# A change to a kernel

A Trainium2 kernel in raw Bass for eight cores. Each change is traced through the code before it is run; then its result is given, and at the end why.

## The inputs

From the reference program:

~~~python
D_MODEL = 1024
BATCH = 2
SEQ = 8192
DEPTH = 1
ATTN_HEADS = 8
HEAD_DIM = 64
ATTN_W = ATTN_HEADS * HEAD_DIM
MOBA_BLOCK = 256
MOBA_TOPK = 3
Q_CHUNK = 64
POOL_GROUPS = 4
POOL_GROUP_W = 128
POOL_W = POOL_GROUPS * POOL_GROUP_W
POOL_WINDOWS = (2, 4, 8, 16)
NUM_BUCKETS = 32
MAX_DISTANCE = 128
D_FF = 2816
CONV_W = 3
EPS = 1e-6
IN_W = 3 * ATTN_W + POOL_W + 2 * D_MODEL
def setup_inputs(seed: int = 0) -> dict:
    key = jax.random.key(seed)
    ks = jax.random.split(key, 20)
    L, D = DEPTH, D_MODEL
    nrm = lambda k, shape, s: jax.random.normal(k, shape, jnp.float32) * s
    return {
        "x": nrm(ks[0], (BATCH, SEQ, D), 1.0),
        "c": nrm(ks[1], (BATCH, D), 1.0),
        "ada_w": nrm(ks[2], (L, D, 6 * D), 0.1 * D ** -0.5),
        "ada_b": nrm(ks[3], (L, 6 * D), 0.02),
        "norm1_g": 1.0 + nrm(ks[4], (L, D), 0.05),
        "w_in": nrm(ks[5], (L, D, IN_W), D ** -0.5),
        "q_norm_g": 1.0 + nrm(ks[6], (L, HEAD_DIM), 0.05),
        "k_norm_g": 1.0 + nrm(ks[7], (L, HEAD_DIM), 0.05),
        "rel_bias": nrm(ks[8], (NUM_BUCKETS, ATTN_HEADS), 0.5),
        "pool_w": nrm(ks[9], (L, POOL_GROUPS, POOL_GROUP_W, POOL_GROUP_W), POOL_GROUP_W ** -0.5),
        "pool_scale": 1.0 + nrm(ks[10], (L, POOL_W), 0.1),
        "w_branch_attn": nrm(ks[11], (L, ATTN_W, D), ATTN_W ** -0.5),
        "w_branch_pool": nrm(ks[12], (L, POOL_W, D), POOL_W ** -0.5),
        "w_out": nrm(ks[13], (L, D, D), D ** -0.5),
        "norm2_g": 1.0 + nrm(ks[14], (L, D), 0.05),
        "w_up": nrm(ks[15], (L, D, 2 * D_FF), D ** -0.5),
        "conv_w": nrm(ks[16], (L, CONV_W, 2 * D_FF), CONV_W ** -0.5),
        "conv_b": nrm(ks[17], (L, 2 * D_FF), 0.02),
        "w_down": nrm(ks[18], (L, D_FF, D), D_FF ** -0.5),
    }
~~~

## The kernel

This version passes the check below. Parts that the changes do not touch are left out, as marked.

~~~python
import numpy as np
import ml_dtypes
from contextlib import ExitStack
import concourse.bass as bass
import concourse.mybir as mybir
from concourse.bass_utils import run_bass_kernel_spmd
F32 = mybir.dt.float32
BF16 = mybir.dt.bfloat16
AF = mybir.ActivationFunctionType
ALU = mybir.AluOpType
AX = mybir.AxisListType
ENGS = ['sync', 'scalar', 'vector', 'gpsimd', 'tensor']
NEG = -30000.0
EPS = 1e-6
NOWN = 16
NHT = 16
SCHED_PHASES = [True, True, True, True, True, True]
QT = NOWN * 128 + NHT
QP = QT + 112
class Op:
    __slots__ = ('eng', 'fn', 'deps', 'flag', 'val', 'sem', 'is_dma', 'dur', 'fin', 'mode', 'force', 'slack', 'bg')
class Prog:
    def __init__(self, nc, stack):
# ... lines 24 to 27 left out
        for e in ['scalar', 'vector', 'gpsimd', 'tensor']:
            self.esem[e] = stack.enter_context(nc.semaphore('es_' + e))
# ... lines 30 to 35 left out
        self.cur_slack = 0.0
        self.extra = None
    def _conf(self, key):
        name, slot = key if isinstance(key, tuple) else (key, None)
        st = self.state.setdefault(name, {})
        if slot is None:
            return name, slot, list(st.keys())
        ks = []
        if slot in st:
            ks.append(slot)
        if None in st:
            ks.append(None)
        return name, slot, ks
    def op(self, eng, fn, reads=(), writes=(), dma=None, dur=0.3, mode=None):
        o = Op()
        o.dur = dur
        o.fin = None
        o.mode = mode
        o.force = None
        o.slack = self.cur_slack
        o.bg = False
        o.eng = eng
        o.fn = fn
        o.deps = []
        o.flag = False
        o.val = None
        o.sem = None
        o.is_dma = dma is not None
        deps = o.deps
        if self.extra is not None:
            deps.append(self.extra)
        for key in reads:
            name, slot, ks = self._conf(key)
            st = self.state[name]
            for k in ks:
                w = st[k][0]
                if w is not None:
                    deps.append(w)
        for key in writes:
            name, slot, ks = self._conf(key)
            st = self.state[name]
            for k in ks:
                w, rd = st[k]
                if w is not None:
                    deps.append(w)
                deps.extend(rd)
        for key in reads:
            name, slot = key if isinstance(key, tuple) else (key, None)
            st = self.state[name]
            if slot not in st:
                st[slot] = [None, []]
            st[slot][1].append(o)
        for key in writes:
            name, slot = key if isinstance(key, tuple) else (key, None)
            st = self.state[name]
            if slot is None:
                st.clear()
            st[slot] = [o, []]
        if dma is not None:
            if dma not in self.dsem:
                self.dsem[dma] = [self.stack.enter_context(self.nc.semaphore('ds_' + dma)), 0, None]
            d = self.dsem[dma]
            if d[2] is not None:
                deps.append(d[2])
            d[1] += 16
            d[2] = o
            o.sem = d[0]
            o.val = d[1]
        self.ops.append(o)
        self.last = o
        return o
    def schedule(self, W=48, LAT=0.35):
        pend = {e: [] for e in ENGS}
# ... lines 109 to 116 left out
        while remaining:
            best = None
            for e in ENGS:
# ... lines 120 to 125 left out
                for o in w:
                    ready = te
                    ok = True
                    sl = o.slack
                    for d in o.deps:
                        f = d.fin
                        if f is None:
                            ok = False
                            break
                        f += (LAT if (d.eng != e or d.is_dma) else 0.15) + sl
                        if f > ready:
                            ready = f
                    if ok and e == 'tensor' and o.mode != pemode[0]:
                        ready = max(ready, te + 0.4)
                    if ok and o.bg:
                        ready = max(ready, te) + 0.25
                    if ok and (best is None or ready < best[0] - 1e-9):
# ... lines 143 to 158 left out
        self.sim_time = max(tnow.values())
    def emit(self, final=False):
        nc = self.nc
        if SCHED_PHASES[self.phase_idx]:
# ... lines 163 to 232 left out
def build_nc():
    nc = bass.Bass("TRN2", target_bir_lowering=False)
    din = lambda n, s, d=F32: nc.dram_tensor(n, list(s), d, kind="ExternalInput").ap()
# ... lines 236 to 244 left out
    traw_d = din("traw", [128, 8, 640])
# ... lines 246 to 258 left out
    wba_d = din("wba", [512, 1024])
# ... lines 260 to 263 left out
    convb_d = din("convb", [128, 44])
    wdown_d = din("wdown", [2816, 1024])
    shiftm_d = din("shiftm", [128, 64])
    out_d = nc.dram_tensor("out", [2048, 1024], F32, kind="ExternalOutput").ap()
    KS = nc.dram_tensor("KS", [8, 64, 8192], BF16, kind="Internal").ap()
    VS = nc.dram_tensor("VS", [8, 128, 64 * 64], BF16, kind="Internal").ap()
    QS = nc.dram_tensor("QS", [8, 64, QT], BF16, kind="Internal").ap()
    SGS = nc.dram_tensor("SGS", [16, 128, QT], BF16, kind="Internal").ap()
    X1S = nc.dram_tensor("X1S", [NOWN, 128, 1024], F32, kind="Internal").ap()
    ARENA_KB = 206
    with ExitStack() as st:
        arena = st.enter_context(nc.sbuf_tensor("arena", [128, ARENA_KB * 256], F32))
        psum = st.enter_context(nc.psum_tensor("psum", [128, 4096], F32))
        a32 = arena
        a16 = arena.bitcast(BF16)
        ps16 = psum.bitcast(BF16)
        P = Prog(nc, st)
        class Alloc:
            def __init__(self, base_kb, limit_kb):
                self.off = int(base_kb * 1024)
                self.limit = int(limit_kb * 1024)
            def __call__(self, shape, dt, parts=128):
                n = 1
                for s in shape:
# ... lines 288 to 299 left out
                return v
        def bank(i, n=512, parts=128, off=0):
            return psum[0:parts, i * 512 + off: i * 512 + off + n]
        def bank16(i, n=1024, parts=128):
            return ps16[0:parts, i * 1024: i * 1024 + n]
        def fs(ap):
            n = 1
            for d in ap.shape[1:]:
                n *= d
            return n
        def rk(n):
            return 32 if n <= 32 else (64 if n <= 64 else 128)
        def edur(eng, n):
            if eng == 'scalar':
                return 0.15 + n / 1150.0
            if eng == 'vector':
                return 0.16 + n / 950.0
            return 0.25 + n / 450.0
        def MM(out, lhsT, rhs, start, stop, R, W):
            d = max(0.07, 0.01 + fs(rhs) / 2350.0)
            if lhsT.dtype == F32:
                d *= 4
            P.op('tensor', lambda e: e.matmul(out, lhsT=lhsT, rhs=rhs, start=start, stop=stop), R, W, dur=d,
                 mode=(rk(lhsT.shape[0]), rk(fs(lhsT)), lhsT.dtype == F32, False))
        def TR(out, in_, ident, R, W):
            P.op('tensor', lambda e: e.transpose(out, in_, ident), R, W, dur=(0.42 if in_.dtype == F32 else 0.12),
                 mode=(rk(in_.shape[0]), rk(fs(in_)), in_.dtype == F32, True))
        def ACT(out, in_, func, R, W, **kw):
            P.op('scalar', lambda e: e.activation(out=out, in_=in_, func=func, **kw), R, W,
                 dur=edur('scalar', fs(in_)) + (0.1 if 'accum_out' in kw else 0.0))
        def DMA(q, out, in_, R, W, sem):
            nb = fs(out) * out.shape[0] * (4 if out.dtype == F32 else 2)
            P.op(q, lambda e: e.dma_start(out=out, in_=in_), R, W, dma=sem, dur=2.0 + nb / 120000.0)
        def TT(eng, out, in0, in1, op, R, W):
            P.op(eng, lambda e: e.tensor_tensor(out=out, in0=in0, in1=in1, op=op), R, W, dur=edur(eng, fs(out)))
        def TS(eng, out, in0, s1, s2, op0, op1, R, W):
            if op1 is None:
                P.op(eng, lambda e: e.tensor_scalar(out=out, in0=in0, scalar1=s1, scalar2=None, op0=op0), R, W,
                     dur=edur(eng, fs(out)))
            else:
                P.op(eng, lambda e: e.tensor_scalar(out=out, in0=in0, scalar1=s1, scalar2=s2, op0=op0, op1=op1), R, W,
                     dur=edur(eng, fs(out)))
        def STT(out, in0, scalar, in1, op0, op1, R, W):
            P.op('vector', lambda e: e.scalar_tensor_tensor(out=out, in0=in0, scalar=scalar, in1=in1, op0=op0, op1=op1), R, W,
                 dur=edur('vector', fs(out)))
        def CP(eng, out, in_, R, W):
            if eng == 'scalar':
                P.op('scalar', lambda e: e.copy(out, in_), R, W, dur=edur(eng, fs(out)))
            else:
                P.op(eng, lambda e: e.tensor_copy(out, in_), R, W, dur=edur(eng, fs(out)))
        def MEMSET(eng, ap, val, W):
            P.op(eng, lambda e: e.memset(ap, val), (), W, dur=edur(eng, fs(ap)))
        def RECIP(out, in_, R, W):
            P.op('vector', lambda e: e.reciprocal(out, in_), R, W, dur=0.08 + 8 * fs(out) / 900.0)
        crr = [0]
        def CDMA(out, in_, W, cast=False):
            crr[0] += 1
            q = 'gpsimd' if cast else 'sync'
            DMA(q, out, in_, (), W, ('cg%d' if cast else 'cs%d') % (crr[0] % 4))
        G = Alloc(0, 34)
# ... lines 360 to 362 left out
        ident_bf = G([128], BF16)
# ... lines 364 to 373 left out
        PA = Alloc(34, 52)
        p_own = PA([NOWN, 512], BF16)
        p_halo = PA([2, 512], BF16)
        attnT = Alloc(52, 85)([8, QT], BF16, parts=64)
        h2T = Alloc(173.5, 206)([8, QT], BF16)
        kmeanT = G([8, 32], BF16)
        T0 = Alloc(52, 200)
        cT = T0([8], F32)
        cact = T0([8], F32)
# ... lines 383 to 459 left out
        def zbank():
            zrr[0] += 1
            return 1 + (zrr[0] % 3)
        def own(wt):
            return wt < 64 and wt % 8 >= 6
        def hT_of(wt):
            if not own(wt):
                return hTs[wt % 2], ('hTs', wt % 2)
            gp, tl = (wt // 8) % 2, wt % 8 - 6
            return hTg[gp][:, :, tl * 128:(tl + 1) * 128], ('hTg%d' % gp, tl)
# ... lines 470 to 489 left out
        def headnorm(zb, dst, dkey, smk, sm):
            ACT(sq, bank(zb), AF.Square, [('ps', zb)], ['sq'])
            P.op('vector', lambda e: e.tensor_reduce(out=sm, in_=sq.rearrange("p (h d) -> p h d", d=64),
                                                      axis=AX.X, op=ALU.add), ['sq'], [smk])
            ACT(sm, sm, AF.Sqrt, [smk], [smk], scale=1.0 / 64.0, bias=epsb)
            RECIP(sm, sm, [smk], [smk])
            TT('vector', dst.rearrange("p (h d) -> p h d", d=64), bank(zb).rearrange("p (h d) -> p h d", d=64),
               sm.unsqueeze(2).to_broadcast([128, 8, 64]), ALU.mult, [('ps', zb), smk], [dkey])
# ... lines 498 to 599 left out
        ACT(kmp, kms, AF.Copy, ['kms', 'gk256'], ['kmp'], scale=gk256)
        kmT4 = kmeanT[0:64].rearrange("p (hp two) b -> p hp two b", two=2)
        DMA('sync', kmT4[:, :, 0, :], kmp[0:64], ['kmp'], [('kmeanT', 0)], 'kmt')
        DMA('sync', kmT4[:, :, 1, :], kmp[64:128], ['kmp'], [('kmeanT', 1)], 'kmt')
        P.emit()
        T2 = Alloc(85, 206)
        Kaug = [T2([8192], BF16, parts=96) for _ in range(2)]
        Vaug = [T2([64, 128], BF16) for _ in range(2)]
        Vld = T2([64 * 64], BF16)
        Qaug = [T2([QP], BF16, parts=96) for _ in range(2)]
        Ttab = T2([8, 640], F32)
        cmask = T2([640], F32)
        rb31 = T2([8], F32)
        validb = T2([17, 32], F32)
        notown = T2([17, 32], BF16)
        shiftm = T2([64], F32)
        gm = T2([17], F32)
        sc_off = T2.off
        PT = [T2([4, 256], BF16) for _ in range(3)]
        tmpS = T2([4, 256], F32)
        sc_end = T2.off
        GA_ = Alloc(sc_off / 1024.0, sc_end / 1024.0)
        gA = GA_([17, 32], F32)
        gB = GA_([17, 32], F32)
        gE = GA_([17, 32], F32)
        Mf = GA_([17, 96], BF16)
        SCK = [('PT', 0), ('PT', 1), ('PT', 2), 'tmpS']
        Osb = [T2([256], F32) for _ in range(2)]
        CDMA(Ttab, traw_d, ['Ttab'])
        CDMA(cmask, cmask_d, ['cmask'])
        CDMA(rb31, rb31_d, ['rb31'])
        CDMA(validb, validb_d, ['validb'])
        CDMA(notown, notown_d, ['notown'])
        CDMA(shiftm, shiftm_d, ['shiftm'])
        for i in range(2):
            CDMA(Kaug[i][64:96], onehot_d, [('Kaug1h', i)])
            MEMSET('gpsimd', Vaug[i][:, :, 64:128], 1.0, [('Vaug1', i)])
            MEMSET('gpsimd', Qaug[i][0:64, QT:QP], 0.0, [('Qaugz', i)])
        hbias = T2([8, 2, 2], F32)
        for h in range(8):
            STT(Ttab[:, h, :], Ttab[:, h, :], rb31[:, h:h + 1], cmask, ALU.subtract, ALU.add,
                ['Ttab', 'rb31', 'cmask'], ['Ttab'])
        for ktl in range(2):
            CP('vector', hbias[:, :, ktl, :], Ttab[:, :, 382 - 128 * ktl: 384 - 128 * ktl], ['Ttab'], ['hbias'])
        srr = [0]
        prr = [0]
        orr = [0]
        mrr = [0]
        def p2_loads(h):
            hbuf = h % 2
            DMA('sync', Kaug[hbuf][0:64], KS[h], ['KS'], [('Kaug', hbuf)], 'ka%d' % hbuf)
            DMA('sync', Vld, VS[h], ['VS'], ['Vld'], 'vld')
            vl3 = Vld.rearrange("p (t d) -> p t d", d=64)
            for qd in range(4):
                CP('vector', Vaug[hbuf][:, qd * 16:(qd + 1) * 16, 0:64], vl3[:, qd * 16:(qd + 1) * 16, :],
                   ['Vld'], [('Vaug', hbuf)])
            DMA('sync', Qaug[hbuf][0:64, 0:QT], QS[h], ['QS'], [('Qaug', hbuf)], 'qa%d' % hbuf)
        def p2_gate_all(h):
            hbuf = h % 2
            nt = 17
            gps = psum[:, 0:nt * 32].rearrange("p (t n) -> p t n", n=32)
            gk = [('ps', 0), ('ps', 1)]
            for ti in range(nt):
                MM(gps[:, ti, :], Qaug[hbuf][0:64, ti * 128:(ti + 1) * 128], kmeanT[0:64, h, :], True, True,
                   [('Qaug', hbuf), ('Qaugz', hbuf), 'kmeanT'], [('ps', ti // 16)])
            m = gm
            mb = m.unsqueeze(2).to_broadcast([128, nt, 32])
            def rmax(src):
                P.op('vector', lambda e: e.tensor_reduce(out=m, in_=src, axis=AX.X, op=ALU.max), SCK, ['gm'],
                     dur=0.15 + nt * 32 / 900.0)
            MEMSET('vector', Mf, 0.0, SCK)
            TT('vector', gA, gps, validb, ALU.add, gk + ['validb'], SCK)
            rmax(gA)
            TT('vector', gE, gA, mb, ALU.is_equal, ['gm'], SCK)
            STT(gB, gE, -2e30, gA, ALU.mult, ALU.add, [], SCK)
            rmax(gB)
            TT('vector', gE, gB, mb, ALU.is_equal, ['gm'], SCK)
            STT(gB, gE, -2e30, gB, ALU.mult, ALU.add, [], SCK)
            rmax(gB)
            TS('vector', m, m, -1e29, None, ALU.max, None, ['gm'], ['gm'])
            TT('vector', gE, gA, mb, ALU.is_ge, ['gm'], SCK)
            TS('vector', gE, gE, 1.0, -NEG, ALU.subtract, ALU.mult, [], SCK)
            TT('vector', Mf[:, :, 64:96], gE, notown, ALU.mult, ['notown'], SCK)
            for ti in range(nt):
                bk = 2 + ti // 8
                TR(ps16[0:96, bk * 1024 + (ti % 8) * 128: bk * 1024 + (ti % 8 + 1) * 128], Mf[:, ti, :], ident_bf,
                   SCK + ['ident_bf'], [('ps', bk)])
            for bk in range(2, 5):
                t_lo, t_hi = (bk - 2) * 8, min(nt, (bk - 1) * 8)
                if t_lo >= nt:
                    continue
                n_ = (t_hi - t_lo) * 128
                CP('vector', Qaug[hbuf][64:96, t_lo * 128: t_hi * 128], ps16[64:96, bk * 1024: bk * 1024 + n_],
                   [('ps', bk)], [('Qmask', hbuf)])
        pending_fin = []
        def p2_halo(h, oi):
            hbuf = h % 2
            Ops = bank(6, 16)
            Kk = [('Kaug', hbuf), ('Kaug1h', hbuf)]
            sp = srr[0] % 3
            srr[0] += 1
            sf = psum[:, sp * 1024: sp * 1024 + 992]
            for kt_ in range(62):
                MM(sf[:, kt_ * 16:(kt_ + 1) * 16], Kaug[hbuf][0:96, kt_ * 128:(kt_ + 1) * 128],
                   Qaug[hbuf][0:96, 2048:2064], True, True,
                   Kk + [('Qaug', hbuf), ('Qmask', hbuf)], [('ps', 2 * sp + kt_ // 32)])
            sk = [('ps', 2 * sp), ('ps', 2 * sp + 1)]
            for sl in range(8):
                v = sf.rearrange("p (k q) -> p k q", q=16)[:, 8 * sl + 4:8 * sl + 6, 2 * sl:2 * sl + 2]
                TT('vector', v, v, hbias[:, h, :, :], ALU.add, sk + ['hbias'], sk)
            pi = prr[0] % 3
            prr[0] += 1
            pf = PT[pi].rearrange("p k q -> p (k q)")
            ACT(pf[:, 0:992], sf, AF.Exp, sk, [('PT', pi)])
            for kt_ in range(62):
                MM(Ops, Vaug[hbuf][:, kt_, :], pf[:, kt_ * 16:(kt_ + 1) * 16], kt_ == 0, kt_ == 61,
                   [('Vaug', hbuf), ('Vaug1', hbuf), ('PT', pi)], [('ps', 6)])
        def p2_chunk(h, ci, hooks):
            hbuf = h % 2
            oi = orr[0] % 2
            orr[0] += 1
            ob = 6
            if ci == 8:
                nq, qc0 = 16, 2048
            else:
                b, nq, q0, qc0 = 4 * ci + 3, 256, 0, ci * 256
            Ops = bank(ob, nq)
            Kk = [('Kaug', hbuf), ('Kaug1h', hbuf)]
            if ci == 8:
                p2_halo(h, oi)
                for gi in sorted(hooks):
                    for fnc in hooks[gi]:
                        fnc(P.last)
            far = list(range(0, b - 1)) if ci < 8 else []
            fgroups = [far[i:i + 2] for i in range(0, len(far), 2)]
            groups = [(fgroups[0], False), ([b - 1, b], True)] + [(g, False) for g in fgroups[1:]] if ci < 8 else []
            npv = sum(2 * len(g) for g, _ in groups)
            pvc = 0
            for gi, (grp, near) in enumerate(groups):
                sp = srr[0] % 3
                srr[0] += 1
                sv = psum[:, sp * 1024:(sp + 1) * 1024].rearrange("p (k q) -> p k q", q=256)
                skeys = [('ps', 2 * sp + i) for i in range(len(grp))]
                for i, n in enumerate(grp):
                    for ktl in range(2):
                        kt_ = 2 * n + ktl
                        MM(sv[:, 2 * i + ktl, 0:nq], Kaug[hbuf][0:96, kt_ * 128:(kt_ + 1) * 128],
                           Qaug[hbuf][0:96, qc0:qc0 + nq], True, True,
                           Kk + [('Qaug', hbuf), ('Qmask', hbuf)], [('ps', 2 * sp + i)])
                pi = prr[0] % 3
                prr[0] += 1
                nk = 2 * len(grp)
                if near:
                    for i, n in enumerate(grp):
                        for ktl in range(2):
                            j0 = q0 + (128 if n == b else 384) - 128 * ktl
                            TT('vector', tmpS[:, 2 * i + ktl, 0:nq], sv[:, 2 * i + ktl, 0:nq],
                               Ttab[:, h, j0:j0 + nq], ALU.add, [('ps', 2 * sp + i), 'Ttab'], ['tmpS'])
                    ACT(PT[pi][:, 0:nk, 0:nq], tmpS[:, 0:nk, 0:nq], AF.Exp, ['tmpS'], [('PT', pi)])
                else:
                    ACT(PT[pi][:, 0:nk, 0:nq], sv[:, 0:nk, 0:nq], AF.Exp, skeys, [('PT', pi)])
                for i, n in enumerate(grp):
                    for ktl in range(2):
                        kt_ = 2 * n + ktl
                        MM(Ops, Vaug[hbuf][:, kt_, :], PT[pi][:, 2 * i + ktl, 0:nq], pvc == 0,
                           pvc == npv - 1, [('Vaug', hbuf), ('Vaug1', hbuf), ('PT', pi)], [('ps', ob)])
                        pvc += 1
                if gi in hooks:
                    for fnc in hooks[gi]:
                        fnc(P.last)
            CP('vector', Osb[oi][:, 0:nq], Ops, [('ps', ob)], [('Osb', oi)])
            def fin1(anchor):
                RECIP(Osb[oi][64:128, 0:nq], Osb[oi][64:128, 0:nq], [('Osb', oi)], [('Osb', oi)])
            def fin2(anchor):
                shp = psum[0:64, 7 * 512: 7 * 512 + nq]
                P.extra = anchor
                P.cur_slack = 1.0
                MM(shp, shiftm, Osb[oi][:, 0:nq], True, True, [('Osb', oi), 'shiftm'], [('ps', 7)])
                P.extra = None
                TT('vector', attnT[0:64, h, qc0:qc0 + nq], Osb[oi][0:64, 0:nq], shp, ALU.mult,
                   [('Osb', oi), ('ps', 7)], [('attnT', h)])
                P.cur_slack = 0.0
            pending_fin.append((fin1, fin2))
        p2_loads(0)
        p2_gate_all(0)
        p2_loads(1)
        for h in range(8):
            for ci in range(9):
                hooks = {}
                if pending_fin:
                    f1, f2 = pending_fin.pop(0)
                    hooks.setdefault(1, []).append(f1)
                    hooks.setdefault(min(5, 2 * ci + 1), []).append(f2)
                p2_chunk(h, ci, hooks)
            if h + 1 < 8:
                p2_gate_all(h + 1)
            if h + 2 < 8:
                p2_loads(h + 2)
        while pending_fin:
            f1, f2 = pending_fin.pop(0)
            f1(None)
            f2(None)
        P.emit()
        T3 = Alloc(85, 173.5)
        Wba = T3([8, 1024], BF16, parts=64)
        Wbp = T3([4, 1024], BF16)
        poolw = T3([4, 128], BF16)
        Wout = T3([8, 1024], BF16)
        Am = T3([16, 128], BF16)
        AH = T3([20, 128], BF16)
        AHH = T3([4, 8], BF16)
# ... lines 811 to 817 left out
        xo = T3([1024], F32)
        x1t = T3([1024], F32)
        tmp3 = T3([1024], F32)
        h2b = T3([1024], BF16)
        junk3 = T3([1024], BF16)
        small3 = T3([16], F32)
        CDMA(Wba, wba_d.rearrange("(h d) c -> d h c", d=64), ['Wba'], cast=True)
        CDMA(Wbp, wbp_d.rearrange("(g p) c -> p g c", p=128), ['Wbp'], cast=True)
        CDMA(poolw, poolw_d, ['poolw'], cast=True)
        CDMA(Wout, wout_d.rearrange("(k p) c -> p k c", p=128), ['Wout'], cast=True)
        CDMA(Am, amat_d, ['Am'])
        CDMA(AH, ah_d, ['AH'])
# ... lines 830 to 832 left out
        def warm(n):
            anchor = P.last
            for _ in range(n):
                P.extra = anchor
                MM(bank(1), Wout[:, 0, 0:128], Wout[:, 1, 0:512], True, True, ['Wout'], [('ps', 1)])
                P.last.bg = True
            P.extra = None
        xorr = [0]
        for (tf, ntl) in chunks:
            halo = tf == 16
            N = 16 if halo else ntl * 128
# ... lines 844 to 868 left out
            for mt in range(8):
                si = mt % 2
                DMA('sync', sgc[si][:, 0, 0:N], SGS[mt, :, tok0:tok0 + N], (), [('sgc', si)], 'sgc%d' % si)
                DMA('sync', sgc[si][:, 1, 0:N], SGS[8 + mt, :, tok0:tok0 + N], (), [('sgc', si)], 'sgc%d' % si)
                ba, bp = 2 + (mt % 2), 4 + (mt % 2)
                for hh in range(8):
                    MM(bank(ba, N), Wba[0:64, hh, mt * 128:(mt + 1) * 128], attnT[0:64, hh, tok0:tok0 + N],
                       hh == 0, hh == 7, ['Wba', 'attnT'], [('ps', ba)])
                for g in range(4):
                    MM(bank(bp, N), Wbp[:, g, mt * 128:(mt + 1) * 128], pool2T[:, g, 0:N], g == 0, g == 3,
                       ['Wbp', 'pool2T'], [('ps', bp)])
                TT('vector', t1[:, 0:N], bank(ba, N), sgc[si][:, 0, 0:N], ALU.mult, [('ps', ba), ('sgc', si)], ['t1'])
                TT('vector', t2[:, 0:N], bank(bp, N), sgc[si][:, 1, 0:N], ALU.mult, [('ps', bp), ('sgc', si)], ['t2'])
                TT('vector', mergedT[:, mt, 0:N], t1[:, 0:N], t2[:, 0:N], ALU.add, ['t1', 't2'], [('mergedT', mt)])
                warm(3)
# ... lines 884 to 964 left out
        for ti in range(NOWN):
# ... lines 966 to 976 left out
        P.emit(final=True)
    return nc
def _t5_bucket_np(d):
    n = np.maximum(d, 0)
    nf = np.maximum(n, 1).astype(np.float32)
    large = 16 + (np.log(nf / np.float32(16)) / np.float32(np.log(128 / 16)) * np.float32(16)).astype(np.int32)
    large = np.minimum(large, 31)
    return np.where(n < 16, n, large)
_NC_CACHE = {}
def kernel(x, c, ada_w, ada_b, norm1_g, w_in, q_norm_g, k_norm_g, rel_bias, pool_w,
# ... lines 987 to 992 left out
    w_branch_attn = f(w_branch_attn)[0]; w_branch_pool = f(w_branch_pool)[0]; w_out = f(w_out)[0]
    norm2_g = f(norm2_g)[0]; w_up = f(w_up)[0]; conv_w = f(conv_w)[0]; conv_b = f(conv_b)[0]; w_down = f(w_down)[0]
    if 'nc' not in _NC_CACHE:
        _NC_CACHE['nc'] = build_nc()
    nc = _NC_CACHE['nc']
    kl = np.arange(128)[:, None]
    jj = np.arange(640)[None, :]
    dd = jj - 128 - kl
    bidx = _t5_bucket_np(dd)
    traw = np.zeros((128, 8, 640), np.float32)
    for h in range(8):
        traw[:, h, :] = np.where(dd >= 0, rel_bias[bidx, h], 0.0)
    cmask = np.where(dd >= 0, 0.0, NEG).astype(np.float32)
    rb31 = np.ascontiguousarray(np.broadcast_to(rel_bias[31][None, :], (128, 8))).astype(np.float32)
    onehot = np.zeros((32, 8192), np.float32)
    for n in range(32):
        onehot[n, n * 256:(n + 1) * 256] = 1.0
    onehot = onehot.astype(ml_dtypes.bfloat16)
    shiftm = np.zeros((128, 64), np.float32)
    shiftm[64 + np.arange(64), np.arange(64)] = 1.0
    wins = [2, 4, 8, 16]
    tp = np.arange(128)[:, None]
    tt = np.arange(128)[None, :]
    A_std = np.zeros((128, 16, 128), np.float32)
    for g, w in enumerate(wins):
        cur = np.where((tt - tp >= 0) & (tt - tp < w), 1.0 / w, 0.0) - (tp == tt)
        prev = np.where((tt + 128 - tp) < w, 1.0 / w, 0.0)
# ... lines 1020 to 1030 left out
    common = {
# ... lines 1032 to 1040 left out
        "wdown": w_down, "shiftm": shiftm,
    }
    A_prev = A_std[96:128, 4:8, :]
    AH = np.zeros((128, 20, 128), np.float32)
    AHH = np.zeros((128, 4, 8), np.float32)
# ... lines 1046 to 1057 left out
    for core in range(8):
# ... lines 1059 to 1069 left out
        for ti in range(16):
# ... lines 1071 to 1093 left out
    for core in range(8):
# ... lines 1095 to 1099 left out
~~~

## The check

Each version is built for the chip and then run in the instruction-level simulator with its race detector on. The run must end, and the outputs must be finite and agree with the reference within bounds. A version can fail by a data race, a semaphore race, a deadlock, NaN or inf, wrong values, a read of memory that it has not written, or a refusal by the build. The simulator fills memory that was never written with NaN and refuses most reads of bytes that still belong to an earlier tile.

## Change 1, to the kernel above

~~~diff
--- before.py
+++ after.py
@@ -132,7 +132,7 @@
                         if f is None:
                             ok = False
                             break
-                        f += (LAT if (d.eng != e or d.is_dma) else 0.15) + sl
+                        f += (LAT if (d.eng != e or d.is_dma) else (0.0 if e == 'tensor' else 0.15)) + sl
                         if f > ready:
                             ready = f
                     if ok and e == 'tensor' and o.mode != pemode[0]:
@@ -263,7 +263,6 @@
     convw_d = din("convw", [128, 3, 44])
     convb_d = din("convb", [128, 44])
     wdown_d = din("wdown", [2816, 1024])
-    shiftm_d = din("shiftm", [128, 64])
     out_d = nc.dram_tensor("out", [2048, 1024], F32, kind="ExternalOutput").ap()
     KS = nc.dram_tensor("KS", [8, 64, 8192], BF16, kind="Internal").ap()
     VS = nc.dram_tensor("VS", [8, 128, 64 * 64], BF16, kind="Internal").ap()
@@ -374,7 +373,7 @@
         PA = Alloc(34, 52)
         p_own = PA([NOWN, 512], BF16)
         p_halo = PA([2, 512], BF16)
-        attnT = Alloc(52, 85)([8, QT], BF16, parts=64)
+        attnT = Alloc(52, 69)([4, QT], BF16)
         h2T = Alloc(173.5, 206)([8, QT], BF16)
         kmeanT = G([8, 32], BF16)
         T0 = Alloc(52, 200)
@@ -602,206 +601,194 @@
         DMA('sync', kmT4[:, :, 0, :], kmp[0:64], ['kmp'], [('kmeanT', 0)], 'kmt')
         DMA('sync', kmT4[:, :, 1, :], kmp[64:128], ['kmp'], [('kmeanT', 1)], 'kmt')
         P.emit()
-        T2 = Alloc(85, 206)
+        T2 = Alloc(69, 206)
         Kaug = [T2([8192], BF16, parts=96) for _ in range(2)]
         Vaug = [T2([64, 128], BF16) for _ in range(2)]
         Vld = T2([64 * 64], BF16)
         Qaug = [T2([QP], BF16, parts=96) for _ in range(2)]
-        Ttab = T2([8, 640], F32)
+        Tnear = T2([8, 640], F32)
         cmask = T2([640], F32)
         rb31 = T2([8], F32)
         validb = T2([17, 32], F32)
         notown = T2([17, 32], BF16)
-        shiftm = T2([64], F32)
         gm = T2([17], F32)
-        sc_off = T2.off
-        PT = [T2([4, 256], BF16) for _ in range(3)]
-        tmpS = T2([4, 256], F32)
-        sc_end = T2.off
-        GA_ = Alloc(sc_off / 1024.0, sc_end / 1024.0)
-        gA = GA_([17, 32], F32)
-        gB = GA_([17, 32], F32)
-        gE = GA_([17, 32], F32)
-        Mf = GA_([17, 96], BF16)
-        SCK = [('PT', 0), ('PT', 1), ('PT', 2), 'tmpS']
-        Osb = [T2([256], F32) for _ in range(2)]
-        CDMA(Ttab, traw_d, ['Ttab'])
+        PT = [T2([6, 256], BF16) for _ in range(3)]
+        gA = T2([17, 32], F32)
+        gB = T2([17, 32], F32)
+        gE = T2([17, 32], F32)
+        Mf = T2([17, 96], BF16)
+        Rden = [T2([256], F32) for _ in range(2)]
+        CDMA(Tnear, traw_d, ['Tnear'])
         CDMA(cmask, cmask_d, ['cmask'])
         CDMA(rb31, rb31_d, ['rb31'])
         CDMA(validb, validb_d, ['validb'])
         CDMA(notown, notown_d, ['notown'])
-        CDMA(shiftm, shiftm_d, ['shiftm'])
         for i in range(2):
             CDMA(Kaug[i][64:96], onehot_d, [('Kaug1h', i)])
-            MEMSET('gpsimd', Vaug[i][:, :, 64:128], 1.0, [('Vaug1', i)])
+            MEMSET('gpsimd', Vaug[i][:, :, 64 - 64 * i:128 - 64 * i], 1.0, [('Vaug1', i)])
             MEMSET('gpsimd', Qaug[i][0:64, QT:QP], 0.0, [('Qaugz', i)])
-        hbias = T2([8, 2, 2], F32)
+        MEMSET('gpsimd', Mf, 0.0, ['Mf'])
         for h in range(8):
-            STT(Ttab[:, h, :], Ttab[:, h, :], rb31[:, h:h + 1], cmask, ALU.subtract, ALU.add,
-                ['Ttab', 'rb31', 'cmask'], ['Ttab'])
-        for ktl in range(2):
-            CP('vector', hbias[:, :, ktl, :], Ttab[:, :, 382 - 128 * ktl: 384 - 128 * ktl], ['Ttab'], ['hbias'])
-        srr = [0]
-        prr = [0]
-        orr = [0]
-        mrr = [0]
+            STT(Tnear[:, h, :], Tnear[:, h, :], rb31[:, h:h + 1], cmask, ALU.subtract, ALU.add,
+                ['Tnear', 'rb31', 'cmask'], ['Tnear'])
         def p2_loads(h):
             hbuf = h % 2
+            vo = 64 * hbuf
+            DMA('sync', Qaug[hbuf][0:64, 0:QT], QS[h], ['QS'], [('Qaug', hbuf)], 'qa%d' % hbuf)
             DMA('sync', Kaug[hbuf][0:64], KS[h], ['KS'], [('Kaug', hbuf)], 'ka%d' % hbuf)
             DMA('sync', Vld, VS[h], ['VS'], ['Vld'], 'vld')
             vl3 = Vld.rearrange("p (t d) -> p t d", d=64)
             for qd in range(4):
-                CP('vector', Vaug[hbuf][:, qd * 16:(qd + 1) * 16, 0:64], vl3[:, qd * 16:(qd + 1) * 16, :],
+                CP('gpsimd', Vaug[hbuf][:, qd * 16:(qd + 1) * 16, vo:vo + 64], vl3[:, qd * 16:(qd + 1) * 16, :],
                    ['Vld'], [('Vaug', hbuf)])
-            DMA('sync', Qaug[hbuf][0:64, 0:QT], QS[h], ['QS'], [('Qaug', hbuf)], 'qa%d' % hbuf)
-        def p2_gate_all(h):
+        def p2_gate(h):
             hbuf = h % 2
-            nt = 17
-            gps = psum[:, 0:nt * 32].rearrange("p (t n) -> p t n", n=32)
-            gk = [('ps', 0), ('ps', 1)]
-            for ti in range(nt):
-                MM(gps[:, ti, :], Qaug[hbuf][0:64, ti * 128:(ti + 1) * 128], kmeanT[0:64, h, :], True, True,
-                   [('Qaug', hbuf), ('Qaugz', hbuf), 'kmeanT'], [('ps', ti // 16)])
-            m = gm
-            mb = m.unsqueeze(2).to_broadcast([128, nt, 32])
-            def rmax(src):
-                P.op('vector', lambda e: e.tensor_reduce(out=m, in_=src, axis=AX.X, op=ALU.max), SCK, ['gm'],
-                     dur=0.15 + nt * 32 / 900.0)
-            MEMSET('vector', Mf, 0.0, SCK)
-            TT('vector', gA, gps, validb, ALU.add, gk + ['validb'], SCK)
-            rmax(gA)
-            TT('vector', gE, gA, mb, ALU.is_equal, ['gm'], SCK)
-            STT(gB, gE, -2e30, gA, ALU.mult, ALU.add, [], SCK)
-            rmax(gB)
-            TT('vector', gE, gB, mb, ALU.is_equal, ['gm'], SCK)
-            STT(gB, gE, -2e30, gB, ALU.mult, ALU.add, [], SCK)
-            rmax(gB)
-            TS('vector', m, m, -1e29, None, ALU.max, None, ['gm'], ['gm'])
-            TT('vector', gE, gA, mb, ALU.is_ge, ['gm'], SCK)
-            TS('vector', gE, gE, 1.0, -NEG, ALU.subtract, ALU.mult, [], SCK)
-            TT('vector', Mf[:, :, 64:96], gE, notown, ALU.mult, ['notown'], SCK)
-            for ti in range(nt):
-                bk = 2 + ti // 8
-                TR(ps16[0:96, bk * 1024 + (ti % 8) * 128: bk * 1024 + (ti % 8 + 1) * 128], Mf[:, ti, :], ident_bf,
-                   SCK + ['ident_bf'], [('ps', bk)])
-            for bk in range(2, 5):
-                t_lo, t_hi = (bk - 2) * 8, min(nt, (bk - 1) * 8)
-                if t_lo >= nt:
-                    continue
-                n_ = (t_hi - t_lo) * 128
-                CP('vector', Qaug[hbuf][64:96, t_lo * 128: t_hi * 128], ps16[64:96, bk * 1024: bk * 1024 + n_],
-                   [('ps', bk)], [('Qmask', hbuf)])
-        pending_fin = []
-        def p2_halo(h, oi):
+            gps = psum[:, 7 * 512: 8 * 512].rearrange("p (t n) -> p t n", n=32)
+            mb = gm.unsqueeze(2).to_broadcast([128, 17, 32])
+            steps = []
+            def gmm(ti, o):
+                MM(o, Qaug[hbuf][0:64, ti * 128:(ti + 1) * 128], kmeanT[0:64, h, :], True, True,
+                   [('Qaug', hbuf), ('Qaugz', hbuf), 'kmeanT'], [('ps', 7)])
+            def s1():
+                for ti in range(16):
+                    gmm(ti, gps[:, ti, :])
+                TT('vector', gA[:, 0:16, :], gps, validb[:, 0:16, :], ALU.add, [('ps', 7), 'validb'], ['gA'])
+            def s2():
+                gmm(16, gps[:, 0, :])
+                TT('vector', gA[:, 16, :], gps[:, 0, :], validb[:, 16, :], ALU.add, [('ps', 7), 'validb'], ['gA'])
+            def rmax(src, key):
+                P.op('vector', lambda e: e.tensor_reduce(out=gm, in_=src, axis=AX.X, op=ALU.max), [key], ['gm'],
+                     dur=0.15 + 17 * 32 / 900.0)
+            def s3():
+                rmax(gA, 'gA')
+                TT('vector', gE, gA, mb, ALU.is_equal, ['gA', 'gm'], ['gE'])
+            def s4():
+                STT(gB, gE, -2e30, gA, ALU.mult, ALU.add, ['gE', 'gA'], ['gB'])
+                rmax(gB, 'gB')
+            def s5():
+                TT('vector', gE, gB, mb, ALU.is_equal, ['gB', 'gm'], ['gE'])
+                STT(gB, gE, -2e30, gB, ALU.mult, ALU.add, ['gE', 'gB'], ['gB'])
+            def s6():
+                rmax(gB, 'gB')
+                TS('vector', gm, gm, -1e29, None, ALU.max, None, ['gm'], ['gm'])
+            def s7():
+                TT('vector', gE, gA, mb, ALU.is_ge, ['gA', 'gm'], ['gE'])
+                TS('vector', gE, gE, 1.0, -NEG, ALU.subtract, ALU.mult, ['gE'], ['gE'])
+            def s8():
+                TT('vector', Mf[:, :, 64:96], gE, notown, ALU.mult, ['gE', 'notown'], ['Mf'])
+            def str_(t_lo, t_hi):
+                def f():
+                    for ti in range(t_lo, t_hi):
+                        TR(ps16[0:96, 7 * 1024 + (ti - t_lo) * 128: 7 * 1024 + (ti - t_lo + 1) * 128], Mf[:, ti, :], ident_bf,
+                           ['Mf', 'ident_bf'], [('ps', 7)])
+                    n_ = (t_hi - t_lo) * 128
+                    CP('vector', Qaug[hbuf][64:96, t_lo * 128: t_hi * 128], ps16[64:96, 7 * 1024: 7 * 1024 + n_],
+                       [('ps', 7)], [('Qmask', hbuf)])
+                return f
+            return [s1, s2, s3, s4, s5, s6, s7, s8, str_(0, 8), str_(8, 16), str_(16, 17)]
+        grr = [0]
+        orr = [0]
+        def fin(h, oh, qc0, nq):
+            lo = 64 * (h % 2)
+            hi = 64 - lo
+            o = psum[:, 6 * 512 + oh * 256: 6 * 512 + oh * 256 + nq]
+            R = Rden[oh]
+            RECIP(R[lo:lo + 64, 0:nq], o[hi:hi + 64], [('O', oh)], [('Rden', oh)])
+            TT('vector', attnT[lo:lo + 64, h // 2, qc0:qc0 + nq], o[lo:lo + 64], R[lo:lo + 64, 0:nq], ALU.mult,
+               [('O', oh), ('Rden', oh)], [('attnT', h)])
+        def p2_group(h, units):
             hbuf = h % 2
-            Ops = bank(6, 16)
-            Kk = [('Kaug', hbuf), ('Kaug1h', hbuf)]
-            sp = srr[0] % 3
-            srr[0] += 1
-            sf = psum[:, sp * 1024: sp * 1024 + 992]
+            Kk = [('Kaug', hbuf), ('Kaug1h', hbuf), ('Qaug', hbuf), ('Qmask', hbuf)]
+            sp = grr[0] % 2
+            pi = grr[0] % 3
+            grr[0] += 1
+            for i, (s, n, kind, oh, first, last) in enumerate(units):
+                bk = 3 * sp + i
+                for ktl in range(2):
+                    kt_ = 2 * n + ktl
+                    MM(bank(bk, 256, off=ktl * 256), Kaug[hbuf][0:96, kt_ * 128:(kt_ + 1) * 128],
+                       Qaug[hbuf][0:96, s * 256:(s + 1) * 256], True, True, Kk, [('ps', bk)])
+                if kind == 'own':
+                    TT('vector', bank(bk), bank(bk), Tnear[:, h, 0:512], ALU.add, [('ps', bk), 'Tnear'], [('ps', bk)])
+                elif kind == 'adj':
+                    TT('vector', bank(bk, 128, off=256), bank(bk, 128, off=256), Tnear[:, h, 512:640], ALU.add,
+                       [('ps', bk), 'Tnear'], [('ps', bk)])
+            nu = len(units)
+            ACT(PT[pi].rearrange("p k q -> p (k q)")[:, 0:nu * 512], psum[:, sp * 1536: sp * 1536 + nu * 512], AF.Exp,
+                [('ps', 3 * sp + i) for i in range(nu)], [('PT', pi)])
+            return pi
+        def p2_pv(h, units, pi):
+            hbuf = h % 2
+            for i, (s, n, kind, oh, first, last) in enumerate(units):
+                o = psum[:, 6 * 512 + oh * 256: 6 * 512 + oh * 256 + 256]
+                for ktl in range(2):
+                    MM(o, Vaug[hbuf][:, 2 * n + ktl, :], PT[pi][:, 2 * i + ktl, :], first and ktl == 0, last and ktl == 1,
+                       [('Vaug', hbuf), ('Vaug1', hbuf), ('PT', pi)], [('O', oh), 'Oord'])
+                if last:
+                    fin(h, oh, s * 256, 256)
+        def p2_halo(h):
+            hbuf = h % 2
+            Kk = [('Kaug', hbuf), ('Kaug1h', hbuf), ('Qaug', hbuf), ('Qmask', hbuf)]
+            sp = grr[0] % 2
+            pi = grr[0] % 3
+            grr[0] += 1
+            sf = psum[:, sp * 1536: sp * 1536 + 992]
+            sk = [('ps', 3 * sp), ('ps', 3 * sp + 1)]
             for kt_ in range(62):
                 MM(sf[:, kt_ * 16:(kt_ + 1) * 16], Kaug[hbuf][0:96, kt_ * 128:(kt_ + 1) * 128],
-                   Qaug[hbuf][0:96, 2048:2064], True, True,
-                   Kk + [('Qaug', hbuf), ('Qmask', hbuf)], [('ps', 2 * sp + kt_ // 32)])
-            sk = [('ps', 2 * sp), ('ps', 2 * sp + 1)]
+                   Qaug[hbuf][0:96, 2048:2064], True, True, Kk, [sk[kt_ // 32]])
+            tn = Tnear[:, h, 0:512].rearrange("p (k q) -> p k q", q=256)[:, :, 254:256]
             for sl in range(8):
                 v = sf.rearrange("p (k q) -> p k q", q=16)[:, 8 * sl + 4:8 * sl + 6, 2 * sl:2 * sl + 2]
-                TT('vector', v, v, hbias[:, h, :, :], ALU.add, sk + ['hbias'], sk)
-            pi = prr[0] % 3
-            prr[0] += 1
+                TT('vector', v, v, tn, ALU.add, [sk[(8 * sl + 4) // 32], 'Tnear'], [sk[(8 * sl + 4) // 32]])
+            ACT(PT[pi].rearrange("p k q -> p (k q)")[:, 0:992], sf, AF.Exp, sk, [('PT', pi)])
+            return pi
+        def p2_halo_pv(h, pi, oh):
+            hbuf = h % 2
+            o = psum[:, 6 * 512 + oh * 256: 6 * 512 + oh * 256 + 16]
             pf = PT[pi].rearrange("p k q -> p (k q)")
-            ACT(pf[:, 0:992], sf, AF.Exp, sk, [('PT', pi)])
             for kt_ in range(62):
-                MM(Ops, Vaug[hbuf][:, kt_, :], pf[:, kt_ * 16:(kt_ + 1) * 16], kt_ == 0, kt_ == 61,
-                   [('Vaug', hbuf), ('Vaug1', hbuf), ('PT', pi)], [('ps', 6)])
-        def p2_chunk(h, ci, hooks):
-            hbuf = h % 2
-            oi = orr[0] % 2
+                MM(o, Vaug[hbuf][:, kt_, :], pf[:, kt_ * 16:(kt_ + 1) * 16], kt_ == 0, kt_ == 61,
+                   [('Vaug', hbuf), ('Vaug1', hbuf), ('PT', pi)], [('O', oh), 'Oord'])
+            fin(h, oh, 2048, 16)
+        p2_loads(0)
+        for st_ in p2_gate(0):
+            st_()
+        pend = None
+        for h in range(8):
+            units = []
+            for s in range(8):
+                oh = orr[0] % 2
+                orr[0] += 1
+                own_b = 4 * s + 3
+                seq = [(0, 'far'), (own_b, 'own'), (own_b - 1, 'adj')] + [(n, 'far') for n in range(1, own_b - 1)]
+                for i, (n, kind) in enumerate(seq):
+                    units.append((s, n, kind, oh, i == 0, i == len(seq) - 1))
+            groups = [units[i:i + 3] for i in range(0, len(units), 3)]
+            hoh = orr[0] % 2
             orr[0] += 1
-            ob = 6
-            if ci == 8:
-                nq, qc0 = 16, 2048
-            else:
-                b, nq, q0, qc0 = 4 * ci + 3, 256, 0, ci * 256
-            Ops = bank(ob, nq)
-            Kk = [('Kaug', hbuf), ('Kaug1h', hbuf)]
-            if ci == 8:
-                p2_halo(h, oi)
-                for gi in sorted(hooks):
-                    for fnc in hooks[gi]:
-                        fnc(P.last)
-            far = list(range(0, b - 1)) if ci < 8 else []
-            fgroups = [far[i:i + 2] for i in range(0, len(far), 2)]
-            groups = [(fgroups[0], False), ([b - 1, b], True)] + [(g, False) for g in fgroups[1:]] if ci < 8 else []
-            npv = sum(2 * len(g) for g, _ in groups)
-            pvc = 0
-            for gi, (grp, near) in enumerate(groups):
-                sp = srr[0] % 3
-                srr[0] += 1
-                sv = psum[:, sp * 1024:(sp + 1) * 1024].rearrange("p (k q) -> p k q", q=256)
-                skeys = [('ps', 2 * sp + i) for i in range(len(grp))]
-                for i, n in enumerate(grp):
-                    for ktl in range(2):
-                        kt_ = 2 * n + ktl
-                        MM(sv[:, 2 * i + ktl, 0:nq], Kaug[hbuf][0:96, kt_ * 128:(kt_ + 1) * 128],
-                           Qaug[hbuf][0:96, qc0:qc0 + nq], True, True,
-                           Kk + [('Qaug', hbuf), ('Qmask', hbuf)], [('ps', 2 * sp + i)])
-                pi = prr[0] % 3
-                prr[0] += 1
-                nk = 2 * len(grp)
-                if near:
-                    for i, n in enumerate(grp):
-                        for ktl in range(2):
-                            j0 = q0 + (128 if n == b else 384) - 128 * ktl
-                            TT('vector', tmpS[:, 2 * i + ktl, 0:nq], sv[:, 2 * i + ktl, 0:nq],
-                               Ttab[:, h, j0:j0 + nq], ALU.add, [('ps', 2 * sp + i), 'Ttab'], ['tmpS'])
-                    ACT(PT[pi][:, 0:nk, 0:nq], tmpS[:, 0:nk, 0:nq], AF.Exp, ['tmpS'], [('PT', pi)])
+            gsteps = p2_gate(h + 1) if h + 1 < 8 else []
+            for gi, grp in enumerate(groups + [None]):
+                if gi == 3 and h + 1 < 8:
+                    p2_loads(h + 1)
+                if grp is not None:
+                    pi = p2_group(h, grp)
                 else:
-                    ACT(PT[pi][:, 0:nk, 0:nq], sv[:, 0:nk, 0:nq], AF.Exp, skeys, [('PT', pi)])
-                for i, n in enumerate(grp):
-                    for ktl in range(2):
-                        kt_ = 2 * n + ktl
-                        MM(Ops, Vaug[hbuf][:, kt_, :], PT[pi][:, 2 * i + ktl, 0:nq], pvc == 0,
-                           pvc == npv - 1, [('Vaug', hbuf), ('Vaug1', hbuf), ('PT', pi)], [('ps', ob)])
-                        pvc += 1
-                if gi in hooks:
-                    for fnc in hooks[gi]:
-                        fnc(P.last)
-            CP('vector', Osb[oi][:, 0:nq], Ops, [('ps', ob)], [('Osb', oi)])
-            def fin1(anchor):
-                RECIP(Osb[oi][64:128, 0:nq], Osb[oi][64:128, 0:nq], [('Osb', oi)], [('Osb', oi)])
-            def fin2(anchor):
-                shp = psum[0:64, 7 * 512: 7 * 512 + nq]
-                P.extra = anchor
-                P.cur_slack = 1.0
-                MM(shp, shiftm, Osb[oi][:, 0:nq], True, True, [('Osb', oi), 'shiftm'], [('ps', 7)])
-                P.extra = None
-                TT('vector', attnT[0:64, h, qc0:qc0 + nq], Osb[oi][0:64, 0:nq], shp, ALU.mult,
-                   [('Osb', oi), ('ps', 7)], [('attnT', h)])
-                P.cur_slack = 0.0
-            pending_fin.append((fin1, fin2))
-        p2_loads(0)
-        p2_gate_all(0)
-        p2_loads(1)
-        for h in range(8):
-            for ci in range(9):
-                hooks = {}
-                if pending_fin:
-                    f1, f2 = pending_fin.pop(0)
-                    hooks.setdefault(1, []).append(f1)
-                    hooks.setdefault(min(5, 2 * ci + 1), []).append(f2)
-                p2_chunk(h, ci, hooks)
-            if h + 1 < 8:
-                p2_gate_all(h + 1)
-            if h + 2 < 8:
-                p2_loads(h + 2)
-        while pending_fin:
-            f1, f2 = pending_fin.pop(0)
-            f1(None)
-            f2(None)
+                    pi = p2_halo(h)
+                if pend is not None:
+                    pend()
+                if grp is not None:
+                    pend = lambda h=h, grp=grp, pi=pi: p2_pv(h, grp, pi)
+                else:
+                    pend = lambda h=h, pi=pi, hoh=hoh: p2_halo_pv(h, pi, hoh)
+                if gi >= 16 and gi % 2 == 0 and gsteps:
+                    gsteps.pop(0)()
+            while gsteps:
+                gsteps.pop(0)()
+        pend()
         P.emit()
-        T3 = Alloc(85, 173.5)
-        Wba = T3([8, 1024], BF16, parts=64)
+        T3 = Alloc(69, 173.5)
+        Wba = T3([4, 1024], BF16)
         Wbp = T3([4, 1024], BF16)
         poolw = T3([4, 128], BF16)
         Wout = T3([8, 1024], BF16)
@@ -821,7 +808,7 @@
         h2b = T3([1024], BF16)
         junk3 = T3([1024], BF16)
         small3 = T3([16], F32)
-        CDMA(Wba, wba_d.rearrange("(h d) c -> d h c", d=64), ['Wba'], cast=True)
+        CDMA(Wba, wba_d.rearrange("(h d) c -> d h c", d=128), ['Wba'], cast=True)
         CDMA(Wbp, wbp_d.rearrange("(g p) c -> p g c", p=128), ['Wbp'], cast=True)
         CDMA(poolw, poolw_d, ['poolw'], cast=True)
         CDMA(Wout, wout_d.rearrange("(k p) c -> p k c", p=128), ['Wout'], cast=True)
@@ -871,9 +858,9 @@
                 DMA('sync', sgc[si][:, 0, 0:N], SGS[mt, :, tok0:tok0 + N], (), [('sgc', si)], 'sgc%d' % si)
                 DMA('sync', sgc[si][:, 1, 0:N], SGS[8 + mt, :, tok0:tok0 + N], (), [('sgc', si)], 'sgc%d' % si)
                 ba, bp = 2 + (mt % 2), 4 + (mt % 2)
-                for hh in range(8):
-                    MM(bank(ba, N), Wba[0:64, hh, mt * 128:(mt + 1) * 128], attnT[0:64, hh, tok0:tok0 + N],
-                       hh == 0, hh == 7, ['Wba', 'attnT'], [('ps', ba)])
+                for hh in range(4):
+                    MM(bank(ba, N), Wba[:, hh, mt * 128:(mt + 1) * 128], attnT[:, hh, tok0:tok0 + N],
+                       hh == 0, hh == 3, ['Wba', 'attnT'], [('ps', ba)])
                 for g in range(4):
                     MM(bank(bp, N), Wbp[:, g, mt * 128:(mt + 1) * 128], pool2T[:, g, 0:N], g == 0, g == 3,
                        ['Wbp', 'pool2T'], [('ps', bp)])
@@ -996,8 +983,8 @@
         _NC_CACHE['nc'] = build_nc()
     nc = _NC_CACHE['nc']
     kl = np.arange(128)[:, None]
-    jj = np.arange(640)[None, :]
-    dd = jj - 128 - kl
+    qq = np.arange(256)[None, :]
+    dd = np.concatenate([qq - kl, qq - 128 - kl, qq[:, 0:128] + 128 - kl], axis=1)
     bidx = _t5_bucket_np(dd)
     traw = np.zeros((128, 8, 640), np.float32)
     for h in range(8):
@@ -1008,8 +995,6 @@
     for n in range(32):
         onehot[n, n * 256:(n + 1) * 256] = 1.0
     onehot = onehot.astype(ml_dtypes.bfloat16)
-    shiftm = np.zeros((128, 64), np.float32)
-    shiftm[64 + np.arange(64), np.arange(64)] = 1.0
     wins = [2, 4, 8, 16]
     tp = np.arange(128)[:, None]
     tt = np.arange(128)[None, :]
@@ -1038,7 +1023,7 @@
         "wba": w_branch_attn, "wbp": w_branch_pool, "wout": w_out, "wup": w_up,
         "convw": np.ascontiguousarray(conv_w.reshape(3, 44, 128).transpose(2, 0, 1)),
         "convb": np.ascontiguousarray(conv_b.reshape(44, 128).T),
-        "wdown": w_down, "shiftm": shiftm,
+        "wdown": w_down,
     }
     A_prev = A_std[96:128, 4:8, :]
     AH = np.zeros((128, 20, 128), np.float32)
~~~

### Trace

1. Hunks in order.
- `schedule`: the modelled tensor-to-tensor latency goes to 0.0; this touches the ordering estimate only.
- `shiftm_d` and its host array are removed.
- `attnT` becomes [128, 4, QT] bf16 in KiB 52 to 69.
- Phase 2: `T2` starts at 69; `Tnear` replaces `Ttab`; `PT` is [6,256]; `gA`, `gB`, `gE`, `Mf` get their own bytes and keys; `Rden` replaces `Osb`.
- `Vaug` ones and values swap halves by `hbuf`; the copies move to gpsimd.
- The gate uses bank 7 only, in eleven steps.
- Scores use banks `3*sp+i` (0 to 5).
- The output accumulators are two halves of bank 6, keys `('O', oh)` and `'Oord'`; `fin` reads PSUM directly.
- `T3` starts at 69; `Wba` is [128,4,1024]; the branch matmul takes 4 steps of K=128.
- Host `dd` is rebuilt as three pieces.

2. Space. `attnT`: 4 × 2064 × 2 = 16512 bytes against 17408. `T2` has 137 KiB = 140288 bytes. Kaug 32768, Vaug 32768, Vld 8192, Qaug 2 × 2176 × 2 = 8704, Tnear 20480, cmask 2560, rb31 32, validb 2176, notown 1088, gm 68, PT 9216, gA/gB/gE 6528, Mf 3264, Rden 2048: total 129892, about 10 KiB spare. `T3` gains 16 KiB and `Wba` halves. Alignment inside `__call__` is left out.

3. Layout of heads. For even h, `vo = 0` and the ones sit at columns 64:128, so the PV output has values on partitions 0:64 and the denominator on 64:128; `lo = 0`, `hi = 64`. For odd h the ones are at `64 - 64*1 : 128 - 64*1` = 0:64, values at 64:128, `lo = 64`, `hi = 0`. `attnT[lo:lo+64, h//2]` puts head 2k+two, element d, on partition 64·two+d; `Wba` with `d=128` puts row 128k+p there, which is 64(2k+two)+d. They match.

4. Operands of `fin`. `RECIP` has one input, from PSUM at partition `hi`, and an SBUF output at `lo`. The `TT` has one PSUM input and one SBUF input, both at `lo`, so neither the one-PSUM-input limit nor the rule on two SBUF inputs is broken. Whether the builder accepts the 64-partition shift in `RECIP`, the Trainium skill does not say; this stays open. The gpsimd copies and memsets touch SBUF only.

5. Bias table. Own block, ktl 0: distance q − k, columns 0:256; ktl 1: q − 128 − k, columns 256:512, as `bank(bk)` is laid out. Adjacent block, ktl 1: q + 128 − k, added for q < 128 from columns 512:640; for q ≥ 128 the distance is at least 129. For ktl 0 the distance is q + 256 − k ≥ 129. Distances of 128 and more fall in bucket 31, which `rb31` cancels to zero. Halo: old columns 382:384 gave 254 − k, 255 − k; new columns 254:256 give the same, and 510:512 give 126 − k, 127 − k as old 254:256 did. The values agree.

6. Score banks and `PT`. Group g writes banks 3·(g%2)+i under `('ps', bk)`; the `ACT` reads those keys, and group g+2's matmuls depend on it. `PT[g%3]` is read by `p2_pv` of g, traced after `p2_group` of g+1 and before g+3 rewrites it. The halo's `sf` spans banks 3sp and 3sp+1 (992 columns), keyed by `kt_ // 32`; sl = 3 touches tiles 28, 29 and sl = 4 tiles 36, 37, each in the keyed bank. All ordered by keys.

7. Gate and loads. Every gate access to bank 7 carries `('ps', 7)`. `Mf` columns 0:64 are zeroed once under `'Mf'` before the transposes read them. `p2_loads(h+1)` is traced at gi = 3, after the previous head's pending halo PV at gi = 0, so its writes depend on those reads. Units per head: 4s+4 summed over s = 0..7 gives 144, so 48 groups; eleven steps run at gi = 16, 18, …, 36, after the loads.

8. Bank 6: are the two halves kept apart in time? `o` is `psum[:, 6*512 + oh*256 : … + 256]`: columns 3072:3328 for oh 0, 3328:3584 for oh 1, both inside bank 6, on all 128 partitions. Head 0: s = 0 has oh 0 and units 0..3, s = 1 has oh 1 and units 4..11. Group 1 holds units 3, 4, 5. In `p2_pv` for group 1:
- i = 0: two matmuls finish oh 0, then `fin(0, 0, 0, 256)` traces `RECIP` and `TT`, reading `('O', 0)`.
- i = 1: `MM(o, …, first and ktl == 0, …)` writes `('O', 1)` and `'Oord'`.
In `op`, this matmul's dependences are the writer and readers of `('O', 1)` (slot absent, none), the last writer of `'Oord'` (the previous matmul), and the writers of `Vaug`, `Vaug1` and `PT`. `fin` names neither `'Oord'` nor `('O', 1)`, and `_conf` returns only the same slot or the `None` slot. So no edge joins the VectorE reads of oh 0 and the TensorE writes of oh 1; both become ready when unit 3's last matmul ends.

9. Could another edge order them? After `RECIP`, the first matmul certain to depend on `fin` is the start of s = 2 (unit 12, oh 0). Units 4 and 5 already have their `PT` ready, since the same `ACT` produced it for unit 3, so their four matmuls need no further VectorE event. A dependence in the other direction is also absent: `RECIP` depends on the last writer of `('O', 0)` only. `emit` is partly left out; the printed dependence lists contain no such edge. The Trainium skill's page "PSUM — Partial Sum Buffer" states that a TensorE write and a VectorE read in the same bank and quadrant collide even at disjoint columns, with wrong data for the reader, and that guards go by bank. The removed `CP('vector', Osb…, [('ps', ob)], …)` carried exactly that guard: the next chunk's first matmul on `('ps', 6)` depended on it. That guard is gone, and a bank conflict follows at group 1 of head 0.

10. The same pattern later. s = 1 ends at unit 11, the end of group 3; unit 12 writes oh 0 while `fin` reads oh 1. The last unit 143 has oh 1, and the halo PV with `hoh = 0` follows without an edge to that `fin`. The conflict recurs at every chunk boundary.

11. Written-bits. The start matmul of oh 1 clears the bits over all of bank 6 but leaves data. `'Oord'` and in-order matmuls keep the groups one after another, so oh 0 is complete by then and its next use begins with a start flag. No accumulation is lost.

12. Weighing. Space, layout, bias and written-bits close. The partition shift in `RECIP` is an open chance of refusal at build, unsupported by any stated rule. The unordered VectorE read and TensorE write in bank 6 is present on every schedule, first at head 0, group 1. The forecast is a data race reported as a PSUM bank conflict; a pass would need a detector that compares bytes only.

Verdict before the run: it fails with a data race (chance of passing: 22 in 100).

### Result

The version failed with a data race.

~~~text
PsumBankConflict: PSUM bank conflict (core 0): DVE READ(psum) and the earlier PE WRITE(psum) both use PSUM bank 6, partitions 64-95, and nothing orders them: the earlier instruction is PE instruction #3736 and engine DVE is only synchronized with PE instructions through #3732.
Prior Instruction I-9469 :  PE Matmult out=[dt.float32@psum_set+3328:[[4096, 128], [1, 256]]] in=[dt.bfloat16@arena_set+92608:[[105472, 128], [1, 256]], dt.bfloat16@arena_set+53632:[[105472, 128], [1, 128]]] start_tensor_calc=False stop_tensor_calc=False tile_size=(128, 128) tile_position=(0, 0)  update:S[es_tensor]++1
Current Instruction I-8395 : DVE Reciprocal out=[dt.float32@arena_set+49648:[[52736, 64], [1, 256]]] in=[dt.float32@psum_set+265216:[[4096, 64], [1, 256]]]  update:S[es_vector]++1
~~~

## Trying a fix

Steps 8 and 9 found it: PE #3736, I-9469, writes column 3328 (`oh` 1); DVE `Reciprocal` I-8395 reads partition 64, column 3072 (`oh` 0), synchronized only through #3732. Both reads in `fin` must join `'Oord'`, which every bank 6 matmul writes, halo included.

~~~diff
--- before.py
+++ after.py
@@ -694,7 +694,7 @@
             o = psum[:, 6 * 512 + oh * 256: 6 * 512 + oh * 256 + nq]
             R = Rden[oh]
-            RECIP(R[lo:lo + 64, 0:nq], o[hi:hi + 64], [('O', oh)], [('Rden', oh)])
+            RECIP(R[lo:lo + 64, 0:nq], o[hi:hi + 64], [('O', oh), 'Oord'], [('Rden', oh)])
             TT('vector', attnT[lo:lo + 64, h // 2, qc0:qc0 + nq], o[lo:lo + 64], R[lo:lo + 64, 0:nq], ALU.mult,
-               [('O', oh), ('Rden', oh)], [('attnT', h)])
+               [('O', oh), ('Rden', oh), 'Oord'], [('attnT', h)])
         def p2_group(h, units):
             hbuf = h % 2
~~~

The next matmul that writes `'Oord'` now depends on both VectorE readers, while each reader depends on the matmul just traced, the last of its group. So bank 6 has one user at a time. No bytes or banks are added, and every new edge points back in program order, so no cycle arises. The scores and the gate key whole banks. What remains is a hidden fault in values or in left-out phase 3 lines; a pass is likely. Chance of passing: 86 in 100.

The patched version passed the check.

The pass confirms that ordering the two `fin` reads against the `'Oord'` writers removes the conflict; it was not run on a chip. The fault is cured, at chunk ends and at the halo alike. Given up is the overlap of a chunk's reciprocal and multiply with the next chunk's output matmuls; keeping it while `fin` reads PSUM directly would take a second bank, and bank 7 holds the gate. The try says that both reads must join `'Oord'`, which is more than the printed lists need. The multiply reads `('Rden', oh)`, which the reciprocal writes, so a matmul that waits for the multiply also has the reciprocal behind it. The key on the multiply is therefore the one that is needed, and a key on the reciprocal alone would leave the multiply's read of bank 6 unguarded. Neither edited line was tested alone.

## Why change 1 failed

The rule comes from the Trainium skill's "PSUM — Partial Sum Buffer": a TensorE write and a VectorE read in one bank and quadrant collide even at disjoint columns. On a chip, overlapping accesses raise `PSUM_COLLISION` and the reader mostly gets wrong data (not run). Before the change, the copy to `Osb` under `('ps', ob)` protected these lines.

The trace in hindsight. Steps 8 and 9 decided it, and they hold. Step 9 rested partly on the left-out `emit`; the message confirms that no wait was added there. Step 2 left alignment in `__call__` open; the build accepted the space. Step 4's doubt is settled for build and simulator: the patched version keeps the partition-shifted `RECIP`; on the chip it is not run. The trace named no second fault, and none showed; step 10's recurrences go with the same repair.

To carry over. When a change places two accumulators in one PSUM bank under separate dependence keys, compute the bank of each from its column offset. Where they also share a quadrant, check that every VectorE or ScalarE access to one, read or write, is ordered against TensorE writes to the other. Disjoint columns in the same bank and quadrant do not separate them.
